# A change to a kernel

A Trainium2 kernel in Tile. Each change is traced through the code before it is run; then its result is given, and at the end why.

## The inputs

From the reference program:

~~~python
D_MODEL = 1024
BATCH = 1
SEQ = 512
DEPTH = 1
CHUNK = 64
Q_BLOCK = 128
CONV_DIM = D_MODEL // 2
CONV_WIDTH = 3
N_HEADS = 8
NOPE_DIM = 64
ROPE_DIM = 32
V_DIM = 64
Q_LORA = 384
KV_LORA = 256
ROPE_THETA = 10000.0
D_FF = 2816
PLE_DIM = 256
EPS = 1e-6
QK_DIM = NOPE_DIM + ROPE_DIM
SPLIT_SIZES = (CONV_DIM, CONV_DIM, CONV_DIM, Q_LORA, KV_LORA, ROPE_DIM, D_MODEL, D_MODEL)
N_IN = CONV_DIM * 3 + Q_LORA + KV_LORA + ROPE_DIM + 2 * D_MODEL
DEPTH_2 = 2
N_MIXERS = 3
EXPAND = 2
D_INNER = EXPAND * D_MODEL
GLA_HEADS = 4
GLA_DK = D_MODEL // GLA_HEADS
GLA_DV = D_INNER // GLA_HEADS
GLA_RANK = 16
GLA_GATE_NORM = 16.0
GLA_CHUNK = 64
DSA_HEADS = 16
DSA_HEAD_DIM = D_INNER // DSA_HEADS
IDX_HEADS = 8
IDX_DIM = 64
TOPK_MAX = 256
ATTN_SCALE = DSA_HEAD_DIM ** -0.5
INDEX_SCALE = (IDX_HEADS ** -0.5) * (IDX_DIM ** -0.5)
CONV_WIDTH_2 = 31
ROPE_THETA_2 = 500000.0
DSA_ROT_DIM = DSA_HEAD_DIM // 4
IDX_ROT_DIM = IDX_DIM // 4
ALPHA = (2 * DEPTH_2) ** 0.25
NORM_EPS = 1e-5
def setup_inputs(seed=0):
    out = dict(first_inputs(seed))
    for name, value in second_inputs(seed + 1).items():
        if name != "x":
            out[name + "_2"] = value
    return out
def setup_inputs(seed=0):
    import zlib
    import numpy as np
    out = dict(_drawn_inputs(seed))
    spreads = {}
    factors = {'g_q_lat': 8.0,
     'g_kv_lat': 7.359,
     'b_ffn_conv': 7.149,
     'gla_b_a_2': 7.194,
     'gla_gn_g_2': 8.0}
    for name, (base, spread) in spreads.items():
        noise = np.random.default_rng([zlib.crc32(name.encode()), seed]).standard_normal(out[name].shape)
        drawn = base * np.exp(spread * noise) if base else spread * noise
        out[name] = __import__('jax').numpy.asarray(drawn.astype(out[name].dtype))
    for name, factor in factors.items():
        out[name] = (out[name] * factor).astype(out[name].dtype)
    return out
~~~

## The kernel

This version passes the check below. Parts that the changes do not touch are left out, as marked.

~~~python
from contextlib import ExitStack, contextmanager
import numpy as np
import concourse.bass as bass
import concourse.tile as tile
from concourse import mybir
F32 = mybir.dt.float32
F32R = mybir.dt.float32r
I32 = mybir.dt.int32
BF16 = mybir.dt.bfloat16
U32 = mybir.dt.uint32
AF = mybir.ActivationFunctionType
OP = mybir.AluOpType
AX = mybir.AxisListType
S = 512
D = 1024
NB = 4
DC = D // 128
D_FF = 2816
FC = D_FF // 128
EPS = 1e-6
LN_EPS = 1e-5
ALPHA = 4.0 ** 0.25
QK_SCALE = 96.0 ** -0.5
ATTN_SCALE = 128.0 ** -0.5
INDEX_SCALE = (8 ** -0.5) * (64 ** -0.5)
TOPK = 128
NEG = -1.0e30
FILL = -3.0e38
FULL = slice(0, S)
HALVES = (slice(0, S // 2), slice(S // 2, S))
TAKEN = -3.3e38
AHEAD = 40
ORDER = mybir.DependencyInfo(mybir.DependencyClass.NoSync, mybir.DependencyReason.DATA)
ORDERED = "ordered"
WBUFS = 8
TMP = 6
VEC = {}
# ... lines 38 to 43 left out
NVEC = _n
CON = {}
# ... lines 46 to 50 left out
NCON = _n
# ... lines 52 to 66 left out
    i1 = np.concatenate([inv1, inv1])
# ... lines 68 to 81 left out
def program(tc, a, out, upto=99):
    nc = tc.nc
    top = ExitStack()
    wp = top.enter_context(tc.tile_pool(name="wp", bufs=4, reuse_waits="tile"))
    cp = top.enter_context(tc.tile_pool(name="cp", bufs=1, reuse_waits="tile"))
    sp = top.enter_context(tc.tile_pool(name="sp", bufs=2, reuse_waits="tile"))
    pp = top.enter_context(tc.tile_pool(name="pp", bufs=1, space=bass.MemoryType.PSUM))
    pe = nc.tensor
    class Engine:
        def __init__(self, eng):
            self.eng, self.last = eng, None
        def __getattr__(self, name):
            f = getattr(self.eng, name)
            def call(*args, **kw):
                r = f(*args, **kw).ins
                if ORDERED in self.state:
                    if self.last is not None:
                        tc.add_manual_dep(r, self.last.name, ORDER, reason="order of the program")
                    self.last = r
            return call
# ... lines 102 to 104 left out
    def ordered():
        act.last = dve.last = None
        Engine.state.add(ORDERED)
        yield
        Engine.state.clear()
    top.enter_context(tc.manual_schedule(engines={mybir.EngineType.PE}))
    BUFS = {"mm": 3, "s": 2, "t": 2, "o": 1}
    def bank(tag):
        return pp.tile([128, S], F32, name="ps_" + tag, tag=tag, bufs=BUFS[tag])
    def tmp(name, dt=F32):
        return sp.tile([128, S], dt, name=name, tag="tmp", bufs=TMP)
    def f32v(x):
        return x.bitcast(F32)
    def copy(o_, i_, scale=1.0):
        act.activation(o_, i_, AF.Copy, scale=scale)
    def sub(o_, x, y):
        dve.tensor_tensor(o_, x, y, op=OP.subtract)
    def mul(o_, x, y):
        dve.tensor_tensor(o_, x, y, op=OP.mult)
    def add(o_, x, y):
        dve.tensor_tensor(o_, x, y, op=OP.add)
    def split(hi, lo, src, g=None):
        if g is None:
            copy(hi, src)
            sub(lo, src, f32v(hi))
        else:
            copy(hi, src, scale=g)
            dve.scalar_tensor_tensor(lo, src, g, f32v(hi), op0=OP.mult, op1=OP.subtract)
    class Slab:
        def __init__(self, ap, cols):
            self.cols, self.parts = cols, []
            self.step = 512 if cols % 384 else 384
            self.raw = wp.tile([128, 1024], F32, name="raw", tag="raw", bufs=4)
            with tc.high_priority(offset=AHEAD):
                nc.sync.dma_start(self.raw[:, :cols], ap)
        def split(self, n=2):
            for c in range(len(self.parts) * self.step, self.cols, self.step)[:n]:
                n = min(self.step, self.cols - c)
                hi = wp.tile([128, 512], F32R, name="whi", tag="whi", bufs=WBUFS)
                lo = wp.tile([128, 512], F32R, name="wlo", tag="wlo", bufs=WBUFS)
                with tc.high_priority(offset=AHEAD):
                    copy(hi[:, :n], self.raw[:, c:c + n])
                    sub(lo[:, :n], self.raw[:, c:c + n], f32v(hi[:, :n]))
                self.parts.append((hi, lo))
            return self
        def __call__(self, c, m):
            i, o = c // self.step, c % self.step
            assert o + m <= self.step
            return tuple(t_[:, o:o + m] for t_ in self.parts[i])
    def slab(ap, cols):
        return Slab(ap, cols).split()
    def part(ps, w, off, xs, m=128, k0=0, k1=None, cs=FULL):
        n = len(xs)
        for k in range(k0, n if k1 is None else k1):
            hi, lo = w(off + m * k, m)
            rh, rl = (t_[:, cs] for t_ in xs[k])
            pe.matmul(ps[:m, cs], hi, rh, start=(k == 0), stop=False)
            pe.matmul(ps[:m, cs], hi, rl, start=False, stop=False)
            pe.matmul(ps[:m, cs], lo, rh, start=False, stop=(k == n - 1))
    def proj(w, off, xs, m=128, tag="mm", cs=FULL):
        ps = bank(tag)
        part(ps, w, off, xs, m, cs=cs)
        return ps[:, cs]
    def proj_abreast(tiles, xs, tags=("mm", "mm", "mm")):
        pss = [bank(tag) for tag, _ in zip(tags, tiles)]
        for k in range(len(xs)):
            for ps, (w, off, m) in zip(pss, tiles):
                part(ps, w, off, xs, m, k, k + 1)
        return pss
    def mm3(ps, terms):
        n = len(terms)
        for i, ((lh, ll), (rh, rl)) in enumerate(terms):
            pe.matmul(ps, lh, rh, start=(i == 0), stop=False)
            pe.matmul(ps, lh, rl, start=False, stop=False)
            pe.matmul(ps, ll, rh, start=False, stop=(i == n - 1))
    class Stream:
        def __init__(self, steps=()):
            self.steps = list(steps)
        def run(self, n=1):
            for _ in range(min(n, len(self.steps))):
                self.steps.pop(0)()
        def drain(self):
            self.run(len(self.steps))
    drp = top.enter_context(tc.tile_pool(name="drp", bufs=1, space=bass.MemoryType.DRAM))
    vec = cp.tile([128, NVEC], F32, name="vec")
    nc.scalar.dma_start(vec, a["vec"])
    con = cp.tile([128, CON["decay"]], F32, name="con")
    con2 = cp.tile([128, NCON - CON["inv"]], F32, name="con2")
# ... lines 193 to 195 left out
    ones = cp.tile([128, 1], F32, name="ones")
    dve.memset(ones, 1.0)
    def vcol(name, i):
        return vec[:, VEC[name] + i:VEC[name] + i + 1]
    def ccol(name, i):
        j = CON[name] - CON["inv"] + i
        return con2[:, j:j + 1]
    X = cp.tile([128, DC, S], F32, name="X")
    XH = cp.tile([128, DC, S], F32R, name="XH")
    XL = cp.tile([128, DC, S], F32R, name="XL")
    xs = [(XH[:, c, :], XL[:, c, :]) for c in range(DC)]
    class Acc:
        def __init__(self, name):
            self.t = sp.tile([128, S], F32, name="acc_" + name, tag="acc", bufs=2)
            self.begun = set()
        def begin(self, cs):
            new = not self.begun & {cs.start, "all"}
            self.begun.add("all" if cs == FULL else cs.start)
            return new
        def add(self, src, cs=FULL):
            if self.begin(cs):
                dve.tensor_copy(self.t[:, cs], src)
            else:
                add(self.t[:, cs], self.t[:, cs], src)
        def square(self, src, cs=FULL):
            if self.begin(cs):
                act.activation(self.t[:, cs], src, AF.Square)
                return lambda: None
            q = tmp("sq")[:, cs]
            act.activation(q, src, AF.Square)
            return lambda: add(self.t[:, cs], self.t[:, cs], q)
        def add_square(self, src, cs=FULL):
            self.square(src, cs)()
        def total(self, ps, c, blocks=range(NB)):
            for i, b in enumerate(blocks):
                pe.matmul(ps[:, c + i:c + i + 1], self.t[:, b * 128:(b + 1) * 128], ones, start=True, stop=True)
    def small(name, w=NB):
        return sp.tile([128, w], F32, name=name, tag=name, bufs=2)
    def rsqrt(v, name, w=NB):
        y = small(name, w)
        t = small(name + "_t", w)
        steps = [lambda: dve.tensor_scalar(y.bitcast(I32), v.bitcast(I32), 1, None, op0=OP.logical_shift_right),
                 lambda: dve.tensor_scalar(y.bitcast(I32), y.bitcast(I32), -1.0, float(0x5F3759DF), op0=OP.mult,
                                           op1=OP.add)]
        steps += [lambda: dve.scalar_tensor_tensor(t, y, -0.5, v, op0=OP.mult, op1=OP.mult),
                  lambda: mul(t, t, y),
                  lambda: dve.scalar_tensor_tensor(y, t, 1.5, y, op0=OP.add, op1=OP.mult)] * 3
        return y, steps
    def rms(acc, n, eps, name, blocks=range(NB), tag="t", steps=None):
        w = len(blocks)
        ps = bank(tag)
        acc.total(ps, 0, blocks)
        v = small(name + "_v", w)
        y, more = rsqrt(v, name, w)
        more = [lambda: dve.tensor_scalar(v, ps[:, 0:w], 1.0 / n, eps, op0=OP.mult, op1=OP.add)] + more
        if steps is None:
            run(more)
        else:
            steps += more
        return y
    def run(steps):
        for f in steps:
            f()
    def spread(*rs):
        ps = bank("t")
        cols = [r[:, b:b + 1] for r in rs for b in range(r.shape[1])]
        for b, r in enumerate(cols):
            pe.matmul(ps[:, b * 128:(b + 1) * 128], r.to_broadcast([128, 128]), ident, start=True, stop=True)
        return ps
    def seam(tail, stats, norm, fills, ws, xs_, ms=(128, 128, 128)):
        blocks = (range(0, NB // 2), range(NB // 2, NB))
        for t_ in tail:
            t_(HALVES[0])
        tail[0](HALVES[1])
        steps = []
        r = stats(blocks[0], steps)
        run(steps)
        for t_ in tail[1:]:
            t_(HALVES[1])
        for w in ws:
            w.split(1)
        ps_ = spread(*r)
        fills = list(fills)
        c0, kb = max(len(fills) - 2, 1), round(9.5 - 4 / 3 * len(fills))
        pss = [bank(tag) for tag in ("s", "s", "mm")]
        steps = []
        def some(n=1):
            run(steps[:n])
            del steps[:n]
        def chunks(cs, ps_, after):
            late = []
            for c in range(DC):
                now, then = norm(c, cs, ps_)
                for f in now:
                    f()
                    some()
                run(late)
                some()
                late = then
                after(c)
            run(late)
        def abreast(k0, k1, cs):
            for k in range(k0, k1):
                for p_, w, m in zip(pss, ws, ms):
                    part(p_, w, 0, xs_, m, k, k + 1, cs)
        def after_a(c):
            nonlocal r
            if fills:
                fills.pop(0)()
            if c == 1:
                r = stats(blocks[1], steps)
            if c0 <= c < c0 + len(ws):
                ws[c - c0].split(1)
        with ordered():
            chunks(HALVES[0], ps_, after_a)
            some(len(steps))
            abreast(0, kb, HALVES[0])
            ps_ = spread(*r)
            abreast(kb, DC, HALVES[0])
            chunks(HALVES[1], ps_, lambda c: None)
            abreast(0, DC, HALVES[1])
        return pss
    def pt_view(t_, t):
        v = t_[:, t * 128:(t + 1) * 128]
        return bass.AP(tensor=v.tensor, offset=v.offset, ap=[v.ap[0], [384, t + 1], [1, 128]])
    def pt_tiles(pool, bufs, w=1664):
        hi = pool.tile([128, w], F32R, name="pthi", tag="pthi", bufs=bufs)
        lo = pool.tile([128, w], F32R, name="ptlo", tag="ptlo", bufs=bufs)
        for t_ in (hi, lo):
            nc.gpsimd.memset(t_[:, 1408:1536].bitcast(F32), 0.0)
        return hi, lo
    def pt_terms(pt, j):
        c0 = min(j, 2) * 128
        return c0, tuple(t_[:, j * 384 + c0:j * 384 + S] for t_ in pt)
    def weighted(ps, m, vs, pt):
        for j in range(NB):
            c0, r = pt_terms(pt, j)
            vh, vl = vs[j]
            for i, (l_, r_) in enumerate(((vh, r[0]), (vh, r[1]), (vl, r[0]))):
                pe.matmul(ps[:m, c0:], l_, r_, start=(j == 0 and i == 0), stop=(j == NB - 1 and i == 2))
    def soft_exp(p_, src, scale, nb, sm):
        act.activation(p_, src, AF.Exp, bias=nb, scale=scale, accum_out=sm)
        dve.reciprocal(sm, sm)
        dve.tensor_scalar(p_, p_, sm, None, op0=OP.mult)
    def soft_t(p_, t, pt):
        n = (t + 1) * 128
        ps = bank("t")
        for j in range(t + 1):
            pe.transpose(ps[:, j * 128:(j + 1) * 128], p_[:, j * 128:(j + 1) * 128], ident)
        pv = ps[:, :n].rearrange("p (j c) -> p j c", c=128)
        hi, lo = pt_view(pt[0], t), pt_view(pt[1], t)
        copy(hi, pv)
        sub(lo, pv, f32v(hi))
    def angles(dst, pos, i):
        ang, n_ = tmp("ang"), tmp("turn")
        magic = 12582912.0
        dve.tensor_scalar(ang, pos, ccol("inv", i), None, op0=OP.mult)
        dve.tensor_scalar(n_, ang, float(np.float32(1 / (2 * np.pi))), ccol("off", i), op0=OP.mult, op1=OP.add)
        dve.tensor_scalar(n_, n_, magic, None, op0=OP.add)
        dve.tensor_scalar(n_, n_, magic, None, op0=OP.subtract)
        for c in COS_STEPS:
            dve.scalar_tensor_tensor(ang, n_, -c, ang, op0=OP.mult, op1=OP.add)
        dve.tensor_scalar(ang, ang, ccol("offpi", i), 3.1415925, op0=OP.add, op1=OP.min)
        dve.tensor_scalar(ang, ang, -3.1415925, None, op0=OP.max)
        act.activation(dst, ang, AF.Sin)
    class Emb:
        def __init__(self, name, pt_ap, w_ap):
            self.name, self.pt_ap, self.w_ap = name, pt_ap, w_ap
            self.E, self.away = None, {}
        def load(self, pool):
            self.w = {}
            self.x = []
            for k in range(2):
                pr = tmp("pr")
                nc.sync.dma_start(pr, self.pt_ap[:, k * S:(k + 1) * S])
                h_ = pool.tile([128, S], F32R, name=f"{self.name}h{k}", bufs=1)
                l_ = pool.tile([128, S], F32R, name=f"{self.name}l{k}", bufs=1)
                split(h_, l_, pr)
                self.x.append((h_, l_))
        def hold(self, pool):
            self.E = pool.tile([128, DC, S], F32, name="E" + self.name, bufs=1)
            for i, d in self.away.items():
                nc.sync.dma_start(self.E[:, i, :], d)
        def steps(self, *tiles):
            ws = {j: slab(self.w_ap[j // 2][:, j % 2 * 512:j % 2 * 512 + 512], 512)
                  for j in sorted({i // 2 for i in tiles})}
            return [lambda i=i: self.tile(i, ws[i // 2]) for i in tiles]
        def step(self, *tiles):
            run(self.steps(*tiles))
        def tile(self, i, w):
            ps = proj(w, (i % 2) * 256, self.x)
            if self.E is None:
                t_ = tmp("eaway")
                copy(t_, ps)
                self.away[i] = drp.tile([128, S], F32, name=f"{self.name}d{i}", bufs=1)
                nc.sync.dma_start(self.away[i], t_)
            else:
                copy(self.E[:, i, :], ps)
    def pool(stack, name, side=None, bufs=1):
        return stack.enter_context(tc.tile_pool(name=name, bufs=bufs, reuse_waits="tile", side=side))
    emb1 = Emb("e1", a["pT"], a["w_ple_proj"])
    emb2 = Emb("e2", a["p2T"][0], a["ple_w"][0])
    LAST, LAST_OUT = 3, 6
    FILLS = (0, 1, 2, 3, 4, 5), (), (3, 4, 5, 6), (2, 3, 4), (5, 6, 7)
# ... lines 400 to 406 left out
    for c0, c1 in ((0, 1), (1, 2), (2, 4), (4, 6), (6, 8)):
        with tc.high_priority(offset=AHEAD):
# ... lines 409 to 413 left out
    acc = Acc("x")
    for c in range(DC):
        acc.add_square(X[:, c, :])
    QNH = ap_.tile([128, 3, S], F32R, name="QNH")
    QNL = ap_.tile([128, 3, S], F32R, name="QNL")
    KVH = ap_.tile([128, 2, S], F32R, name="KVH")
    KVL = ap_.tile([128, 2, S], F32R, name="KVL")
    accq, acck = Acc("q"), Acc("kv")
    for i, ps in enumerate(proj_abreast([(lambda c, m, i=i: w_first[c // 128](128 * i, m), 0, 128)
                                         for i in range(3)], xs)):
# ... lines 424 to 426 left out
        ps = proj(slab(w_in[i], 1024), 0, xs, tag="s")
# ... lines 428 to 431 left out
    CV = [X[:, 4 + c, :] for c in range(4)]
    r_u2 = small("ru2")
    mul(r_u2, r_u, r_u)
    def latent(acc_, n, name):
        ps_ = bank("t")
        acc_.total(ps_, 0)
        v = small(name + "_v")
        dve.scalar_tensor_tensor(v, ps_[:, 0:NB], 1.0 / n, r_u2, op0=OP.mult, op1=OP.mult)
        dve.tensor_scalar(v, v, EPS, None, op0=OP.add)
        r, steps = rsqrt(v, name)
        run(steps)
        o_ = small(name + "_r")
        mul(o_, r, r_u)
        return o_
    kr = proj(slab(w_in[2], 1024), 0, xs)
    copy(rub, spread(r_u))
    rub2 = ap_.tile([128, S], F32, name="rub2")
# ... lines 449 to 464 left out
    KT, QT = ([tuple(ap_.tile([128, S], F32R, name=f"{n}{p}{par}") for p in "hl") for par in range(2)]
# ... lines 466 to 479 left out
    mkq = ap_.tile([1, 128], BF16, name="mkq")
    mkk = ap_.tile([1, 128], BF16, name="mkk")
# ... lines 482 to 487 left out
        def c_half(k0, k1):
            if k0 == 0:
                st["ps"] = bank("mm")
                st["w"] = slab(w_in[3 + 3 * c], 1024)
            part(st["ps"], st["w"], 0, xs, 128, k0, k1)
            if k1 == DC:
                st["ac"] = tmp("ac")
                copy(st["ac"], st["ps"])
# ... lines 496 to 510 left out
        def b_half(k0, k1):
            if k0 == 0:
                st["ps"] = bank("mm")
                st["w"] = slab(w_in[5 + 3 * c], 1024)
            part(st["ps"], st["w"], 0, xs, 128, k0, k1)
            if k1 == DC:
                mul(CV[c], st["ps"], CV[c])
# ... lines 518 to 523 left out
    VH = ap_.tile([128, NB, 512], F32R, name="VH")
    VL = ap_.tile([128, NB, 512], F32R, name="VL")
    wv = slab(a["w_kv_v"], 1024)
    for b in range(NB):
        ps = bank("s" if b % 2 else "mm")
# ... lines 529 to 532 left out
    OBH = m1.tile([128, 4, S], F32R, name="OBH")
    OBL = m1.tile([128, 4, S], F32R, name="OBL")
    WQ, PR, MX = {}, {}, {}
    def mla_k(p):
        ps_ = proj(slab(a["w_kv_k"][:, p * 256:(p + 1) * 256], 256), 0, kvn)
        kf = tmp("kf")
        mul(kf, ps_, rkb)
        for par in range(2):
            r = slice(64 * par, 64 * par + 64)
            split(KT[par][0][r, :], KT[par][1][r, :], kf[r, :])
    def mla_q(h):
        if h % 2 == 0:
            WQ[0] = slab(a["w_q_up"][h // 2], 768)
        ps_ = proj(WQ[0], (h % 2) * 384, qn)
        qf = tmp("qf")
        mul(qf, ps_, TO if h % 2 else TE)
        split(QT[h % 2][0], QT[h % 2][1], qf)
    def mla_s(h, t):
# ... lines 551 to 556 left out
        ps_ = bank("s")
# ... lines 558 to 564 left out
        p_ = PR[h, t] = ap_.tile([128, n], F32, name=f"p{t}", tag=f"p{t}")
        soft_exp(p_, ps_[:, :n], srq[:, t:t + 1], nb, sm)
    def mla_av(h, pt):
        ps_ = bank("o")
        par, p = h % 2, h // 2
        m = 64 * (par + 1)
        weighted(ps_, m, [(VH[:, j, p * 128:p * 128 + m], VL[:, j, p * 128:p * 128 + m]) for j in range(NB)], pt)
        o = slice(64 * par, 64 * par + 64)
        split(OBH[o, p, :], OBL[o, p, :], ps_[o, :])
# ... lines 574 to 604 left out
    CH = mx_.tile([128, 4, S], F32R, name="CH")
    CL = mx_.tile([128, 4, S], F32R, name="CL")
    M1 = my_.tile([128, DC, S], F32, name="M1")
    MH = mx_.tile([128, DC, S], F32R, name="MH")
    ML = mx_.tile([128, DC, S], F32R, name="ML")
# ... lines 610 to 615 left out
    for half, (name, src) in enumerate((("w_a_out", ca), ("w_b_out", ob))):
        for i in range(DC):
# ... lines 618 to 621 left out
            if i % 2 == 0:
                wo = slab(a[name][i // 2], 1024)
            ps = proj(wo, (i % 2) * 512, src)
            if half == 0:
                mul(M1[:, i, :], ps, g)
            else:
                mul(g, ps, g)
                add(g, g, M1[:, i, :])
                split(MH[:, i, :], ML[:, i, :], g)
    ms = [(MH[:, c, :], ML[:, c, :]) for c in range(DC)]
    for c in range(DC):
        nc.sync.dma_start(X[:, c, :], xin[:, c * S:(c + 1) * S])
    def post_norm(tail, y, acc_, gname, pre, fills, ws, xs_, ms=(128, 128, 128)):
        nacc = Acc("n") if pre else None
        sums = []
        def norm(c, cs, ps_):
            t_ = tmp("pn")[:, cs]
            x_, h_, l_ = (b_[:, c, cs] for b_ in (X, XH, XL))
            g_ = vcol(pre, c) if pre else None
            def first():
                dve.scalar_tensor_tensor(t_, y[:, c, cs], vcol(gname, c), ps_[:, HALVES[0]], op0=OP.mult, op1=OP.mult)
            def second():
                add(x_, x_, t_)
                copy(h_, x_, 1.0 if g_ is None else g_)
                if pre:
                    sums.append(nacc.square(x_, cs))
            def last():
                if g_ is None:
                    sub(l_, x_, f32v(h_))
                else:
                    dve.scalar_tensor_tensor(l_, x_, g_, f32v(h_), op0=OP.mult, op1=OP.subtract)
                if pre:
                    sums.pop(0)()
            return (first, second), (last,)
        pss = seam(tail, lambda bs, steps: [rms(acc_, D, EPS, "rp", bs, "o", steps)], norm, fills, ws, xs_, ms)
        return pss, nacc
    def rows(w_ap, i0, i1, xs_, pss=(), tags=()):
        for i, ps_ in enumerate(pss):
            yield i, ps_
        for n, i in enumerate(range(i0 + len(pss), i1)):
            yield i, proj(slab(w_ap[i], 1024), 0, xs_, tag=tags[n] if n < len(tags) else "mm")
    def tail_of(w_ap, tiles, xs_, drain, cols=1024):
        ws = [slab(w_ap[i], cols) for i in tiles]
        return [lambda cs, i=i, w=w: drain(i, proj(w, 0, xs_, cs=cs), cs) for i, w in zip(tiles, ws)]
    def first_of(w_ap):
        return [Slab(w_ap[i], 1024) for i in range(3)]
    Y = M1
    acc = Acc("y")
    def drain_o(i, ps, cs=FULL):
        acc.add_square(ps, cs)
        copy(Y[:, i, cs], ps)
    pss = proj_abreast([(slab(a["w_o"][i], 1024), 0, 128) for i in range(3)], ms)
    for i, ps in rows(a["w_o"], 0, DC - LAST, ms, pss, ("s", "s")):
        drain_o(i, ps)
    tail = tail_of(a["w_o"], range(DC - LAST, DC), ms, drain_o)
    mxs.close()
    emb1.hold(pool(phe, "ple", "right"))
    pss, acc = post_norm(tail, Y, acc, "g_mix_post", "g_ffn_pre", emb1.steps(*FILLS[0]),
                         first_of(a["w_ffn_up"]), xs)
    ph.close()
    def finish():
        for c in range(DC):
            nc.sync.dma_start(out[:, c * S:(c + 1) * S], X[:, c, :])
        top.close()
# ... lines 686 to 690 left out
    Y = fp.tile([128, DC, S], F32, name="Y")
    RU = fp.tile([128, S], F32, name="RU")
    def conv_f(i, ps_):
        s_ = fp.tile([128, S], F32, name="up", tag="up", bufs=2)
        mul(s_, ps_, RU)
        t_ = tmp("upt")
        act.activation(t_, s_, AF.Identity, bias=vcol("b_ffn", i), scale=vcol("conv_ffn", 88 + i))
        dve.scalar_tensor_tensor(t_[:, 1:], s_[:, :S - 1], vcol("conv_ffn", 44 + i), t_[:, 1:],
                                 op0=OP.mult, op1=OP.add)
        dve.scalar_tensor_tensor(t_[:, 2:], s_[:, :S - 2], vcol("conv_ffn", i), t_[:, 2:],
                                 op0=OP.mult, op1=OP.add)
        return t_
    fs, gts = {}, {}
    ups = rows(a["w_ffn_up"], 0, 2 * FC, xs, pss, ("mm", "mm", "o"))
    first = [next(ups) for _ in range(4)]
    r = rms(acc, D, EPS, "rf")
    first.append(next(ups))
    copy(RU, spread(r))
    first.append(next(ups))
    def f_tile(k):
        if k >= FC:
            return
        for j in range(2):
            i, ps_ = first.pop(0) if first else next(ups)
            t_ = conv_f(i, ps_)
            if j == 0:
                gt = t_
                act.activation(gt, gt, AF.Gelu_apprx_tanh)
        mul(t_, t_, gt)
        fs[k] = tuple(fp.tile([128, S], F32R, name="f" + n_, tag="f" + n_, bufs=9) for n_ in "hl")
        split(fs[k][0], fs[k][1], t_)
    groups = ((0, 8), (8, 15), (15, 22))
    nacc = Acc("f")
    f_tile(0)
    for gi, (k0, k1) in enumerate(groups):
# ... lines 726 to 729 left out
        n = (k1 - k0) * 128
        last = gi == len(groups) - 1
        def drain_f(i, ps, cs=FULL):
            if gi == 0:
                copy(Y[:, i, cs], ps)
            else:
                add(Y[:, i, cs], ps, Y[:, i, cs])
                if last:
                    nacc.add_square(Y[:, i, cs], cs)
        pss = proj_abreast([(slab(wd[i], n), 0, 128) for i in range(3)], fx)
        for i in range(DC - LAST if last else DC):
            drain_f(i, pss[i] if i < 3 else proj(slab(wd[i], n), 0, fx, tag="s" if i < 5 else "mm"))
    tail = tail_of(wd, range(DC - LAST, DC), fx, drain_f, n)
    pe2 = ExitStack()
    emb2.load(pool(pe2, "ple2x", "right"))
    pss, _ = post_norm(tail, Y, nacc, "g_ffn_post", None, emb1.steps(6, 7) + emb2.steps(0, 1, 2),
                       first_of(a["w_ple_gate"]), xs)
    ph.close()
    if upto < 3:
        phe.close()
        return finish()
    E_ = emb1.E
    nacc = Acc("e")
    def drain_e(i, ps, cs=FULL):
        g = tmp("pg")[:, cs]
        act.activation(g, ps, AF.Sigmoid)
        mul(E_[:, i, cs], E_[:, i, cs], g)
        nacc.add_square(E_[:, i, cs], cs)
    for i, ps in rows(a["w_ple_gate"], 0, DC - LAST, xs, pss):
        drain_e(i, ps)
    pss, _ = post_norm(tail_of(a["w_ple_gate"], range(DC - LAST, DC), xs, drain_e), E_, nacc, "g_ple_post", None,
                       emb2.steps(*FILLS[2]),
                       [Slab(a["gla_a"], 768)] + [Slab(a["gla_qk"][j], 1024) for j in range(2)],
                       xs, (96, 128, 128))
    pe2.close()
    phe.close()
    if upto < 4:
        return finish()
    def ln_ple(layer, tail, s1, s2, emb, last, fills):
        E_ = emb.E
        def stats(bs, steps):
            ps_ = bank("o")
            s1.total(ps_, 0, bs)
            s2.total(ps_, 2, bs)
            mv = small("ln_mv")
            mu, v = mv[:, 0:2], mv[:, 2:4]
            m2, v2, nm = (small("ln_" + n_, 2) for n_ in ("m2", "v", "nm"))
            r, more = rsqrt(v2, "ln_r", 2)
            steps += [lambda: dve.tensor_scalar(mv, ps_[:, 0:4], 1.0 / D, None, op0=OP.mult),
                      lambda: mul(m2, mu, mu),
                      lambda: sub(v, v, m2),
                      lambda: dve.tensor_scalar(v2, v, 0.0, LN_EPS, op0=OP.max, op1=OP.add)]
            steps += more
            steps.append(lambda: dve.scalar_tensor_tensor(nm, mu, -1.0, r, op0=OP.mult, op1=OP.mult))
            return r, nm
        def norm(c, cs, ps_):
            x_, h_, l_ = (b_[:, c, cs] for b_ in (X, XH, XL))
            t_ = tmp("pn")[:, cs]
            g_, b_ = vcol("ln_g", 8 * layer + c), vcol("ln_b", 8 * layer + c)
            def second():
                add(t_, ps_[:, HALVES[1]], t_)
                act.activation(h_, t_, AF.Identity, bias=b_, scale=g_)
                act.activation(x_, t_, AF.Identity, bias=b_, scale=g_)
            return (lambda: mul(t_, ps_[:, HALVES[0]], x_), second), (lambda: sub(l_, x_, f32v(h_)),)
        w_ap = a["ple_gate_w"][layer]
        pss = seam(tail, stats, norm, fills, first_of(w_ap), xs)
        for i, ps_ in rows(w_ap, 0, DC, xs, pss):
            g_ = tmp("pg")
            act.activation(g_, ps_, AF.Sigmoid)
            mul(g_, g_, E_[:, i, :])
            add(X[:, i, :], X[:, i, :], g_)
            if last:
                nc.sync.dma_start(out[:, i * S:(i + 1) * S], X[:, i, :])
        if not last:
            for i in range(DC):
                split(XH[:, i, :], XL[:, i, :], X[:, i, :])
    WO = {}
    def w_out(name, grp, i, ts, sums=None, cs=FULL):
        if i % 2 == 0 and cs.start == 0:
            WO[name, i] = slab(a[name][4 * grp + i // 2], 1024)
        ps_ = proj(WO[name, i - i % 2], (i % 2) * 512, ts, cs=cs)
        x_ = X[:, i, cs]
        if grp == 0:
            dve.scalar_tensor_tensor(x_, x_, ALPHA, ps_, op0=OP.mult, op1=OP.add)
        else:
            add(x_, ps_, x_)
        if sums:
            sums[0].add(x_, cs)
            sums[1].add_square(x_, cs)
    def w_out_tail(name, ts, sums):
        for i in range(DC - LAST_OUT):
            w_out(name, 3, i, ts, sums)
        return [lambda cs, i=i: w_out(name, 3, i, ts, sums, cs) for i in range(DC - LAST_OUT, DC)]
    ph = ExitStack()
    gp = pool(ph, "gla")
    gqs = ExitStack()
    gq = pool(gqs, "glaq")
    dech = gq.tile([128, 384], F32R, name="dech")
    dec = tmp("dec")[:, 0:384]
    nc.sync.dma_start(dec, a["con"][:, CON["decay"]:CON["decay"] + 384])
    copy(dech, dec)
    W2 = gq.tile([128, 1024], F32R, name="W2")
    for c in range(0, 1024, S):
        w2r = tmp("w2r")
        nc.sync.dma_start(w2r[0:96, :], a["gla_w2"][:, c:c + S])
        copy(W2[0:96, c:c + S], w2r[0:96, :])
        sub(W2[32:64, c:c + S], w2r[32:64, :], f32v(W2[32:64, c:c + S]))
    AS = gq.tile([128, S], F32R, name="AS")
    upper = gq.tile([128, 128], U32, name="upper")
    jp = gq.tile([128, 128], F32, name="jp")
# ... lines 840 to 842 left out
    for i in range(2):
        t_ = gq.tile([128, 128], F32, name=f"diag{i}")
        nc.gpsimd.memset(t_, 0.0)
        dg.append(t_)
    GH, GL, EX, VS, ZS, PTS, TS, QKS, GACC, VW = ({} for _ in range(10))
    def gla_decay(h, b):
        if b == 0:
            GH[h] = gq.tile([128, NB, 256], F32R, name="GH", tag="GH")
            GL[h] = gq.tile([128, NB, 256], F32R, name="GL", tag="GL")
        ps_ = bank("s")
        pe.matmul(ps_[:, :256], AS[0:96, b * 128:(b + 1) * 128], W2[0:96, h * 256:(h + 1) * 256],
                  start=True, stop=True)
        e_ = tmp("ge")[:, 0:256]
        act.activation(e_, ps_[:, :256], AF.Abs)
        act.activation(e_, e_, AF.Exp, scale=-1.0)
        act.activation(e_, e_, AF.Ln, bias=1.0)
        dve.scalar_tensor_tensor(e_, ps_[:, :256], 0.0, e_, op0=OP.min, op1=OP.subtract)
        split(GH[h][:, b, :], GL[h][:, b, :], e_)
    def gla_qk_keep(h, j, ps_):
        QKS[h, j] = gq.tile([128, S], F32, name="gqk", tag="gqk", bufs=4)
        copy(QKS[h, j], ps_, scale=1.0 / 16 if j < 2 else 1.0)
    def gla_qk(h, j):
        gla_qk_keep(h, j, proj(slab(a["gla_qk"][4 * h + j], 1024), 0, xs))
    def gla_exp(h, c, b):
        if (c, b) == (0, 0):
            EX[h] = []
        if b == 0:
            EX[h].append((gq.tile([128, 4, S], F32, name="ex", tag="ex", bufs=2),
                          gq.tile([128, 3, 128], F32, name="far", tag="far", bufs=2)))
        ex, far = EX[h][c]
        ps_ = bank("s")
        for i, g_ in enumerate((GH[h], GL[h])):
            pe.matmul(ps_[:, :384], g_[:, b, c * 128:(c + 1) * 128], dech, start=(i == 0), stop=(i == 1))
        bl = slice(b * 128, (b + 1) * 128)
        act.activation(ex[:, 0:3, bl], ps_[:, :384].rearrange("p (a b) -> p a b", a=3), AF.Exp)
        act.activation(ex[:, 3, bl], ps_[:, 0:128], AF.Exp, scale=-1.0)
        if b < NB - 1:
            return
        q_, k_ = QKS[h, c], QKS[h, 2 + c]
        tot = gq.tile([128, 2], F32, name="tot", tag="tot", bufs=2)
        for i in range(2):
            dve.tensor_copy(tot[:, i:i + 1], ex[:, 2, (i + 1) * 128 + 127:(i + 1) * 128 + 128])
        mul(ex[:, 0, :], ex[:, 0, :], k_)
        mul(ex[:, 1, :], ex[:, 1, :], k_)
        mul(ex[:, 2, :], ex[:, 2, :], q_)
        mul(ex[:, 3, :], ex[:, 3, :], q_)
        q2, q3 = ex[:, 2, 256:384], ex[:, 2, 384:512]
        dve.tensor_scalar(far[:, 0, :], q2, tot[:, 0:1], None, op0=OP.mult)
        dve.tensor_scalar(far[:, 2, :], q3, tot[:, 1:2], None, op0=OP.mult)
        dve.tensor_scalar(far[:, 1, :], far[:, 2, :], tot[:, 0:1], None, op0=OP.mult)
    def gla_v(h, b):
        if b == 0:
            VS[h] = tuple(gp.tile([128, NB, S], F32R, name="gv" + n_, tag="gv" + n_) for n_ in "hl")
            VW[0] = [slab(a["gla_v"][4 * h + k], 1024) for k in range(4)]
        vh, vl = VS[h]
        ps_ = bank("mm")
        bl = slice(b * 128, (b + 1) * 128)
        mm3(ps_, [((xs[k][0][:, bl], xs[k][1][:, bl]),
                   VW[0][k // 2](k % 2 * 512, 512)) for k in range(DC)])
        split(vh[:, b, :], vl[:, b, :], ps_)
    def gla_z(h, i):
        if i == 0:
            ZS[h] = gp.tile([128, 4, S], F32, name="gz", tag="gz")
        ps_ = proj(slab(a["gla_z"][4 * h + i], 1024), 0, xs)
        act.activation(ZS[h][:, i, :], ps_, AF.Silu)
# ... lines 908 to 911 left out
        ps_ = bank("t")
# ... lines 913 to 930 left out
    def gla_av(h, vc):
        vh, vl = VS[h]
        ps_ = bank("o" if vc % 2 else "s")
        vb = slice(vc * 128, (vc + 1) * 128)
        weighted(ps_, 128, [(vh[:, j, vb], vl[:, j, vb]) for j in range(NB)], PTS[h])
        if vc == 0:
            GACC[h] = Acc("o")
        GACC[h].add_square(ps_)
        dve.scalar_tensor_tensor(ZS[h][:, vc, :], ps_, vcol("gn_g", 4 * h + vc), ZS[h][:, vc, :],
                                 op0=OP.mult, op1=OP.mult)
    def gla_norm(h, rb):
        th, tl = (t_[:, :].rearrange("p (a b) -> p a b", a=4) for t_ in PTS[h])
        os_ = ZS[h]
        for vc in range(4):
            mul(os_[:, vc, :], rb, os_[:, vc, :])
            split(th[:, vc, :], tl[:, vc, :], os_[:, vc, :])
        TS[h] = [(th[:, c, :], tl[:, c, :]) for c in range(4)]
    act.activation(AS[0:96, :], pss[0][0:96, :], AF.Identity, bias=ccol("a_one", 0)[0:96, :], scale=1.0)
    sub(AS[64:96, :], pss[0][64:96, :], f32v(AS[64:96, :]))
    gla_qk_keep(0, 0, pss[1])
    gla_qk_keep(0, 1, pss[2])
    gla_qk(0, 2)
    gla_decay(0, 0)
    gla_decay(0, 1)
    gla_qk(0, 3)
    gla_decay(0, 2)
    gla_decay(0, 3)
    back = Stream(lambda c=c, b=b: gla_exp(0, c, b) for c in range(2) for b in range(NB))
    for b in range(NB):
        gla_v(0, b)
# ... lines 961 to 1030 left out
    IC = ip.tile([128, S], F32, name="IC")
    IS = ip.tile([128, S], F32, name="IS")
    RC = dp.tile([128, S], F32, name="RC")
    RS = dp.tile([32, S], F32, name="RS")
# ... lines 1035 to 1044 left out
    def rope_idx(ps_):
        t_, u_ = tmp("ixr"), tmp("ixu")
        dve.stream_shuffle(u_, ps_, ixm)
        mul(t_, ps_, IC)
        mul(u_, u_, IS)
        add(t_, t_, u_)
        return t_
    def rope_head(ps_, hi, lo):
        t_, u_ = tmp("hr"), tmp("hu")[0:32, :]
        dve.stream_shuffle(u_, ps_[0:32, :], swm)
        mul(t_, ps_, RC)
        mul(u_, u_, RS)
        add(t_[0:32, :], t_[0:32, :], u_)
        split(hi, lo, t_)
    KIH = ip.tile([128, S], F32R, name="KIH")
    KIL = ip.tile([128, S], F32R, name="KIL")
    VH = dp.tile([128, NB, 128], F32R, name="dvh")
    VL = dp.tile([128, NB, 128], F32R, name="dvl")
    WI = ip.tile([128, NB, 8], F32, name="WI")
    KH = dp.tile([128, S], F32R, name="dkh")
    KL = dp.tile([128, S], F32R, name="dkl")
    SC = [dp.tile([128, 128 * (t + 1)], F32, name=f"SC{t}") for t in range(NB)]
    QS, ZD, QR = {}, {}, {}
    def dsa_z(h):
        ps_ = proj(slab(dw[7 + 2 * h], 1024), 0, xs)
        ZD[h] = zp.tile([128, S], F32, name=f"dz{h}")
        act.activation(ZD[h], ps_, AF.Silu)
    def dsa_q(h):
        qh = zp.tile([128, S], F32R, name="dqh", tag="dqh", bufs=2)
        ql = zp.tile([128, S], F32R, name="dql", tag="dql", bufs=2)
        rope_head(proj(slab(dw[6 + 2 * h], 1024), 0, xs), qh, ql)
        QS[h] = (qh, ql)
    pss = proj_abreast([(slab(dw[i], 1024), 0, 128) for i in range(3)], xs)
    split(KIH, KIL, rope_idx(pss[0]))
    QR[0] = pss[1], pss[2]
    wv = ip.tile([128, 1088], F32, name="wvi")
    nc.sync.dma_start(wv, a["dsa_vw"])
    wv = wv[:, :].rearrange("p (k c) -> p k c", k=DC)
    def dsa_v(b):
        ps_ = bank("sots"[b])
        for k in range(DC):
            pe.matmul(ps_[:, :136], X[:, k, b * 128:(b + 1) * 128], wv[:, k, :], start=(k == 0), stop=(k == DC - 1))
        split(VH[:, b, :], VL[:, b, :], ps_[:, 0:128])
        dve.tensor_scalar(WI[:, b, :], ps_[:, 128:136], INDEX_SCALE, None, op0=OP.mult)
    def idx_stack(h, r_):
        st = ip.tile([128, S], F32R, name="qst", tag="qst", bufs=2)
        a0, b0 = 64 * (h % 2), 64 - 64 * (h % 2)
        copy(st[a0:a0 + 64, :], r_[a0:a0 + 64, :])
        sub(st[b0:b0 + 64, :], r_[a0:a0 + 64, :], f32v(st[a0:a0 + 64, :]))
        return st
# ... lines 1095 to 1124 left out
    MK = SC
# ... lines 1126 to 1129 left out
    for t in range(1, NB):
# ... lines 1131 to 1134 left out
        wk[t] = ip.tile([128, n], F32, name=f"wk{t}")
    def topk_round(t):
        m8 = ip.tile([128, 8], F32, name="m8", tag="m8", bufs=4)
        dve.max(m8, cur[t])
        dve.match_replace(wk[t], m8, cur[t], TAKEN)
        cur[t] = wk[t]
    ROUNDS = TOPK // 8
# ... lines 1142 to 1160 left out
    HG = 4
    def dsa_s(h, t):
# ... lines 1163 to 1168 left out
        ps_ = bank("s")
        mm3(ps_[:, :n], [((qh[:, bl], ql[:, bl]), (KH[:, :n], KL[:, :n]))])
        n = (t + 1) * 128
        p_ = PR[h, t] = tp.tile([128, n], F32, name=f"dp{t}", tag=f"dp{t}")
# ... lines 1173 to 1175 left out
    def dsa_av(h, pt):
        ps_ = bank("o")
        weighted(ps_, 128, [(VH[:, j, :], VL[:, j, :]) for j in range(NB)], pt)
        mul(ZD[h], ps_, ZD[h])
    PR, MX = {}, {}
# ... lines 1181 to 1184 left out
    ts = None
    fill = Stream()
    rest = Stream(lambda h=h: dsa_z(h) for h in range(13, 16))
    for h in range(16):
# ... lines 1189 to 1207 left out
        if h % HG == HG - 1:
            fill.drain()
            ts = []
            for j in range(h - HG + 1, h + 1):
                th = tp.tile([128, S], F32R, name="dth", tag="dth", bufs=HG)
                tl = tp.tile([128, S], F32R, name="dtl", tag="dtl", bufs=HG)
# ... lines 1214 to 1223 left out
    tail = w_out_tail("dsa_w_out", ts, sums)
# ... lines 1225 to 1232 left out
COS_STEPS = (_C1, _C2, _C3, _C4)
def _tiles(w, m=128):
    k, n = w.shape
    return np.ascontiguousarray(
        w.reshape(k // 128, 128, n // m, m).transpose(2, 1, 0, 3).reshape(n // m, 128, k // 128 * m))
def _pairs(w, n):
    t = _tiles(w)
    return np.ascontiguousarray(t.reshape(t.shape[0] // n, n, 128, -1).transpose(0, 2, 1, 3).reshape(
        t.shape[0] // n, 128, -1))
def _moving(w, k=2, m=512):
    n = w.shape[0] // 128
    return np.ascontiguousarray(
        w.reshape(n // k, k, 128, w.shape[1] // m, m).transpose(3, 0, 2, 1, 4).reshape(-1, 128, k * m))
def _cols(v):
    return np.asarray(v).reshape(-1, 128).T
# ... lines 1248 to 1280 left out
    o["w_ffn_up"] = _tiles(i["w_ffn_up"][0][:, fo])
    o["w_ffn_down"] = _tiles(i["w_ffn_down"][0])
    o["w_ple_proj"] = _pairs(i["w_ple_proj"][0], 4)
    o["w_ple_gate"] = _tiles(i["w_ple_gate"][0])
# ... lines 1285 to 1287 left out
    o["gla_qk"] = _tiles(g[:, qk])
# ... lines 1289 to 1293 left out
    o["gla_a"] = _tiles(ga, 96)[0]
# ... lines 1295 to 1322 left out
def kernel(**inputs):
# ... lines 1324 to 1327 left out
    aps = {k[3:]: nc.dram_tensor(k, v.shape, mybir.dt.from_np(v.dtype), kind="ExternalInput").ap()
           for k, v in arrays.items()}
    o = nc.dram_tensor("out_0", (128, DC * S), F32, kind="ExternalOutput").ap()
# ... lines 1331 to 1336 left out
~~~

## The check

Each version is built for the chip and then run in the instruction-level simulator with its race detector on. The run must end, and the outputs must be finite and agree with the reference within bounds. A version can fail by a data race, a semaphore race, a deadlock, NaN or inf, wrong values, a read of memory that it has not written, or a refusal by the build. The simulator fills memory that was never written with NaN and refuses most reads of bytes that still belong to an earlier tile. Tile gives a tile its slot at its first write; tiles of one tag take their slots in the order in which the code first writes them, while other ready work may be reordered; a deadlock over slots is found when the kernel is built. The race detector takes semaphore waits and drains, with what follows from them, as order. Queue order serves between TensorE's matmuls and transposes, except in the row-tile case below; on another engine it does not order a compute instruction's write after an earlier compute instruction's read, whatever the distance. It also counts as data races, when nothing orders them, two engines on one PSUM bank and 32-partition quadrant, reads included; two matmuls from different row tiles of one tiling mode into one bank and quadrant; and two Pool instructions in which different Q7 cores both read or both write the same 16 partitions, the cores being counted from each operand's start partition. A wait on an engine's compute instruction covers its earlier compute instructions. Most reads of SBUF or PSUM bytes last written under another tensor's name are refused, padding included.

## Change 1, to the kernel above

~~~diff
--- before.py
+++ after.py
@@ -138,15 +138,18 @@
             with tc.high_priority(offset=AHEAD):
                 nc.sync.dma_start(self.raw[:, :cols], ap)
         def split(self, n=2):
-            for c in range(len(self.parts) * self.step, self.cols, self.step)[:n]:
-                n = min(self.step, self.cols - c)
-                hi = wp.tile([128, 512], F32R, name="whi", tag="whi", bufs=WBUFS)
-                lo = wp.tile([128, 512], F32R, name="wlo", tag="wlo", bufs=WBUFS)
+            for _ in range(min(n, -(-self.cols // self.step) - len(self.parts))):
                 with tc.high_priority(offset=AHEAD):
-                    copy(hi[:, :n], self.raw[:, c:c + n])
-                    sub(lo[:, :n], self.raw[:, c:c + n], f32v(hi[:, :n]))
-                self.parts.append((hi, lo))
+                    self.part()()
             return self
+        def part(self):
+            c = len(self.parts) * self.step
+            n = min(self.step, self.cols - c)
+            hi = wp.tile([128, 512], F32R, name="whi", tag="whi", bufs=WBUFS)
+            lo = wp.tile([128, 512], F32R, name="wlo", tag="wlo", bufs=WBUFS)
+            self.parts.append((hi, lo))
+            copy(hi[:, :n], self.raw[:, c:c + n])
+            return lambda: sub(lo[:, :n], self.raw[:, c:c + n], f32v(hi[:, :n]))
         def __call__(self, c, m):
             i, o = c // self.step, c % self.step
             assert o + m <= self.step
@@ -262,7 +265,7 @@
         for b, r in enumerate(cols):
             pe.matmul(ps[:, b * 128:(b + 1) * 128], r.to_broadcast([128, 128]), ident, start=True, stop=True)
         return ps
-    def seam(tail, stats, norm, fills, ws, xs_, ms=(128, 128, 128)):
+    def seam(tail, stats, norm, fills, ws, nxt, xs_, ms=(128, 128, 128)):
         blocks = (range(0, NB // 2), range(NB // 2, NB))
         for t_ in tail:
             t_(HALVES[0])
@@ -272,11 +275,13 @@
         run(steps)
         for t_ in tail[1:]:
             t_(HALVES[1])
-        for w in ws:
-            w.split(1)
+        for n in range(2):
+            for w in ws[:3 - n]:
+                w.split(1)
+        late_parts = {3: ws[2], 6: nxt, 7: nxt}
         ps_ = spread(*r)
         fills = list(fills)
-        c0, kb = max(len(fills) - 2, 1), round(9.5 - 4 / 3 * len(fills))
+        kb = round(9.5 - 4 / 3 * len(fills))
         pss = [bank(tag) for tag in ("s", "s", "mm")]
         steps = []
         def some(n=1):
@@ -291,8 +296,7 @@
                     some()
                 run(late)
                 some()
-                late = then
-                after(c)
+                late = then + after(c)
             run(late)
         def abreast(k0, k1, cs):
             for k in range(k0, k1):
@@ -304,15 +308,14 @@
                 fills.pop(0)()
             if c == 1:
                 r = stats(blocks[1], steps)
-            if c0 <= c < c0 + len(ws):
-                ws[c - c0].split(1)
+            return (late_parts[c].part(),) if c in late_parts else ()
         with ordered():
             chunks(HALVES[0], ps_, after_a)
             some(len(steps))
             abreast(0, kb, HALVES[0])
             ps_ = spread(*r)
             abreast(kb, DC, HALVES[0])
-            chunks(HALVES[1], ps_, lambda c: None)
+            chunks(HALVES[1], ps_, lambda c: ())
             abreast(0, DC, HALVES[1])
         return pss
     def pt_view(t_, t):
@@ -631,7 +634,7 @@
     ms = [(MH[:, c, :], ML[:, c, :]) for c in range(DC)]
     for c in range(DC):
         nc.sync.dma_start(X[:, c, :], xin[:, c * S:(c + 1) * S])
-    def post_norm(tail, y, acc_, gname, pre, fills, ws, xs_, ms=(128, 128, 128)):
+    def post_norm(tail, y, acc_, gname, pre, fills, ws, nxt, xs_, ms=(128, 128, 128)):
         nacc = Acc("n") if pre else None
         sums = []
         def norm(c, cs, ps_):
@@ -653,18 +656,19 @@
                 if pre:
                     sums.pop(0)()
             return (first, second), (last,)
-        pss = seam(tail, lambda bs, steps: [rms(acc_, D, EPS, "rp", bs, "o", steps)], norm, fills, ws, xs_, ms)
+        pss = seam(tail, lambda bs, steps: [rms(acc_, D, EPS, "rp", bs, "o", steps)], norm, fills, ws, nxt, xs_, ms)
         return pss, nacc
-    def rows(w_ap, i0, i1, xs_, pss=(), tags=()):
+    def rows(w_ap, i0, i1, xs_, pss=(), tags=(), pre=None):
         for i, ps_ in enumerate(pss):
             yield i, ps_
         for n, i in enumerate(range(i0 + len(pss), i1)):
-            yield i, proj(slab(w_ap[i], 1024), 0, xs_, tag=tags[n] if n < len(tags) else "mm")
+            yield i, proj(pre if pre and n == 0 else slab(w_ap[i], 1024), 0, xs_, tag=tags[n] if n < len(tags) else "mm")
     def tail_of(w_ap, tiles, xs_, drain, cols=1024):
         ws = [slab(w_ap[i], cols) for i in tiles]
         return [lambda cs, i=i, w=w: drain(i, proj(w, 0, xs_, cs=cs), cs) for i, w in zip(tiles, ws)]
     def first_of(w_ap):
-        return [Slab(w_ap[i], 1024) for i in range(3)]
+        ws = [Slab(w_ap[i], 1024) for i in range(4)]
+        return ws[:3], ws[3]
     Y = M1
     acc = Acc("y")
     def drain_o(i, ps, cs=FULL):
@@ -676,8 +680,9 @@
     tail = tail_of(a["w_o"], range(DC - LAST, DC), ms, drain_o)
     mxs.close()
     emb1.hold(pool(phe, "ple", "right"))
-    pss, acc = post_norm(tail, Y, acc, "g_mix_post", "g_ffn_pre", emb1.steps(*FILLS[0]),
-                         first_of(a["w_ffn_up"]), xs)
+    fills = emb1.steps(*FILLS[0])
+    ws, nxt = first_of(a["w_ffn_up"])
+    pss, acc = post_norm(tail, Y, acc, "g_mix_post", "g_ffn_pre", fills, ws, nxt, xs)
     ph.close()
     def finish():
         for c in range(DC):
@@ -701,7 +706,7 @@
                                  op0=OP.mult, op1=OP.add)
         return t_
     fs, gts = {}, {}
-    ups = rows(a["w_ffn_up"], 0, 2 * FC, xs, pss, ("mm", "mm", "o"))
+    ups = rows(a["w_ffn_up"], 0, 2 * FC, xs, pss, ("mm", "mm", "o"), nxt)
     first = [next(ups) for _ in range(4)]
     r = rms(acc, D, EPS, "rf")
     first.append(next(ups))
@@ -742,8 +747,9 @@
     tail = tail_of(wd, range(DC - LAST, DC), fx, drain_f, n)
     pe2 = ExitStack()
     emb2.load(pool(pe2, "ple2x", "right"))
-    pss, _ = post_norm(tail, Y, nacc, "g_ffn_post", None, emb1.steps(6, 7) + emb2.steps(0, 1, 2),
-                       first_of(a["w_ple_gate"]), xs)
+    fills = emb1.steps(6, 7) + emb2.steps(0, 1, 2)
+    ws, nxt = first_of(a["w_ple_gate"])
+    pss, _ = post_norm(tail, Y, nacc, "g_ffn_post", None, fills, ws, nxt, xs)
     ph.close()
     if upto < 3:
         phe.close()
@@ -755,12 +761,13 @@
         act.activation(g, ps, AF.Sigmoid)
         mul(E_[:, i, cs], E_[:, i, cs], g)
         nacc.add_square(E_[:, i, cs], cs)
-    for i, ps in rows(a["w_ple_gate"], 0, DC - LAST, xs, pss):
+    for i, ps in rows(a["w_ple_gate"], 0, DC - LAST, xs, pss, (), nxt):
         drain_e(i, ps)
-    pss, _ = post_norm(tail_of(a["w_ple_gate"], range(DC - LAST, DC), xs, drain_e), E_, nacc, "g_ple_post", None,
-                       emb2.steps(*FILLS[2]),
-                       [Slab(a["gla_a"], 768)] + [Slab(a["gla_qk"][j], 1024) for j in range(2)],
-                       xs, (96, 128, 128))
+    tail = tail_of(a["w_ple_gate"], range(DC - LAST, DC), xs, drain_e)
+    fills = emb2.steps(*FILLS[2])
+    ws = [Slab(a["gla_a"], 768)] + [Slab(a["gla_qk"][j], 1024) for j in range(3)]
+    qk_next = ws.pop()
+    pss, _ = post_norm(tail, E_, nacc, "g_ple_post", None, fills, ws, qk_next, xs, (96, 128, 128))
     pe2.close()
     phe.close()
     if upto < 4:
@@ -792,8 +799,9 @@
                 act.activation(x_, t_, AF.Identity, bias=b_, scale=g_)
             return (lambda: mul(t_, ps_[:, HALVES[0]], x_), second), (lambda: sub(l_, x_, f32v(h_)),)
         w_ap = a["ple_gate_w"][layer]
-        pss = seam(tail, stats, norm, fills, first_of(w_ap), xs)
-        for i, ps_ in rows(w_ap, 0, DC, xs, pss):
+        ws, nxt = first_of(w_ap)
+        pss = seam(tail, stats, norm, fills, ws, nxt, xs)
+        for i, ps_ in rows(w_ap, 0, DC, xs, pss, (), nxt):
             g_ = tmp("pg")
             act.activation(g_, ps_, AF.Sigmoid)
             mul(g_, g_, E_[:, i, :])
@@ -805,9 +813,10 @@
                 split(XH[:, i, :], XL[:, i, :], X[:, i, :])
     WO = {}
     def w_out(name, grp, i, ts, sums=None, cs=FULL):
-        if i % 2 == 0 and cs.start == 0:
-            WO[name, i] = slab(a[name][4 * grp + i // 2], 1024)
-        ps_ = proj(WO[name, i - i % 2], (i % 2) * 512, ts, cs=cs)
+        key = name, 4 * grp + i // 2
+        if key not in WO:
+            WO[key] = slab(a[name][key[1]], 1024)
+        ps_ = proj(WO[key], (i % 2) * 512, ts, cs=cs)
         x_ = X[:, i, cs]
         if grp == 0:
             dve.scalar_tensor_tensor(x_, x_, ALPHA, ps_, op0=OP.mult, op1=OP.add)
@@ -819,6 +828,8 @@
     def w_out_tail(name, ts, sums):
         for i in range(DC - LAST_OUT):
             w_out(name, 3, i, ts, sums)
+        for j in range((DC - LAST_OUT + 1) // 2, DC // 2):
+            WO[name, 12 + j] = slab(a[name][12 + j], 1024)
         return [lambda cs, i=i: w_out(name, 3, i, ts, sums, cs) for i in range(DC - LAST_OUT, DC)]
     ph = ExitStack()
     gp = pool(ph, "gla")
@@ -861,8 +872,8 @@
     def gla_qk_keep(h, j, ps_):
         QKS[h, j] = gq.tile([128, S], F32, name="gqk", tag="gqk", bufs=4)
         copy(QKS[h, j], ps_, scale=1.0 / 16 if j < 2 else 1.0)
-    def gla_qk(h, j):
-        gla_qk_keep(h, j, proj(slab(a["gla_qk"][4 * h + j], 1024), 0, xs))
+    def gla_qk(h, j, w=None):
+        gla_qk_keep(h, j, proj(w or slab(a["gla_qk"][4 * h + j], 1024), 0, xs))
     def gla_exp(h, c, b):
         if (c, b) == (0, 0):
             EX[h] = []
@@ -949,7 +960,7 @@
     sub(AS[64:96, :], pss[0][64:96, :], f32v(AS[64:96, :]))
     gla_qk_keep(0, 0, pss[1])
     gla_qk_keep(0, 1, pss[2])
-    gla_qk(0, 2)
+    gla_qk(0, 2, qk_next)
     gla_decay(0, 0)
     gla_decay(0, 1)
     gla_qk(0, 3)
~~~

### Trace

1. Hunks in order.
- `Slab.split` now loops over `self.part()()`. The new `part` appends (hi, lo), issues the ACT copy and returns the DVE subtract. Tags `whi`, `wlo` (8 slots each) and `raw` (4).
- `seam` gains `nxt`. Five parts are split before `spread`, then `late_parts = {3: ws[2], 6: nxt, 7: nxt}` inside the ordered block. `c0` goes; `late = then + after(c)`.
- `post_norm` passes `nxt`; `rows` gains `pre`; `first_of` makes four slabs.
- The call sites evaluate `fills` before the slabs; the GLA seam pops the fourth slab as `qk_next`.
- `w_out` keys by `(name, 4*grp + i//2)`; `w_out_tail` preloads slabs; `gla_qk` takes `w`.

2. Arithmetic of `split`. For 1024 columns, 1024 % 384 = 256, so the step is 512 and there are 2 parts. For 896 (last w_down group, 7*128) the step is 512 with parts 512 and 384. For 768 the step is 384 with 2 parts. For 512 and 256 there is one part. `-(-cols // step) - len(parts)` gives those counts, and `c = len(self.parts) * self.step` is taken before the append. The range copied into `hi` equals the range subtracted into `lo`. The method `part` and the outer function `part` do not collide: one is an attribute, the other a local name.

3. Types in `chunks`. `norm` returns `(last,)` in `post_norm` and a one-lambda tuple in `ln_ple`; `after_a` returns a tuple in both branches, and the second pass uses `lambda c: ()`. Tuple plus tuple is legal, and `run` iterates it. The part taken at c=3 has its subtract run at c=4, after that chunk's `now`. The part taken at c=7 has its subtract run by the final `run(late)`. Is any `lo` read before its subtract? `abreast(0, kb, HALVES[0])` comes after `chunks` ends, and `nxt` is read only after `seam` returns, so all eight pairs have their writes in program order before the first matmul on them.

4. Can `whi`/`wlo` deadlock? In the first seam, `tail_of` makes 3 slabs, 6 parts. `emb1.steps(0..5)` makes j = 0, 1, 2 at one part each, so 9 in all; the ninth waits for a tail part. Then five `ws` parts are written. The tail matmuls all precede `spread` in PE order and read none of `ws`, so the tail's slots come back: 3 + 5 = 8, full.
The part at c=3 needs a ninth slot. Fills 0 and 1 use slab j=0 and were issued at c=0 and c=1, so one slot is free. At c=6 slab 1 is finished (fills 2, 3 at c=2, 3). At c=7 slab 2 is finished (fills 4, 5 at c=4, 5). The end state is 6 for `ws` plus 2 for `nxt`, exactly 8.

5. The second seam: `emb1.steps(6, 7)` is one slab and `emb2.steps(0, 1, 2)` two. Slab frees fall after c=1, c=3 and c=4, against demands at 3, 6, 7. The third: tiles 3, 4, 5, 6 give j = 1, 2, 3, freed after c=0, c=2, c=3. The FILLS entries with three tiles, (2,3,4) and (5,6,7), need two slabs each: 2 + 5 = 7, so c=3 takes the eighth slot, and c=6 and c=7 take those freed by c=2. The calls of `ln_ple` are in unprinted lines, so which entry goes where is not shown; both entries fit.

6. Could the ordered chain close a cycle with a slot wait? The ACT copy at c=3 waits for PE fill matmuls of c=0 and c=1. Those need `mm` banks: `pss` holds one of three, and the fills rotate over two, each drained by an ACT copy issued in the same `after_a`, hence earlier than the c=3 copy in the chain. The DVE subtract at c=4 waits for the same fill matmuls and for the hi copy. PE at c=4 does not need those new parts. No edge goes back.

7. `raw` has four slots. `first_of` now takes four: w0, w1, w2, nxt. Does something need a fifth raw before `nxt` is split? The fills were slabbed before `first_of`, so no `Slab` is built in the chunks. But `w_out` in a tail used to build slabs inside `seam`, after `first_of`; with four raws held, a tail slab would wait on raws released only after the tail. The new loop in `w_out_tail` covers this: with `LAST_OUT` = 6, i = 0, 1 use key 12, and `range((8 - 6 + 1) // 2, 4)` is 1, 2, 3, so keys 13, 14, 15. Tail tiles 2..7 ask for i//2 = 1, 2, 3. All are present.

8. whi use of that preload: key 12 takes two parts, keys 13 to 15 take six, total 8. The matmuls of i = 0, 1 come earlier in PE order than the tail, so the two embedding parts that follow take key 12's slots, and the five `ws` parts take the tail's. Same shape as step 4.

9. Keys of `w_out`. Earlier a group overwrote `WO[name, i]`; now the group is in the key, 4*grp + i//2 running 0..15, so no stale slab of another group is hit. The column offset `(i % 2) * 512` over four k-tiles matches a 1024-column slab.

10. Indices of the prefetch. `first_of` gives `w_ap[3]` as `nxt`; `rows` at n=0 asks for i = 0 + len(pss) = 3. For w_ffn_up, w_ple_gate (0 to 5) and the layer gates this is the same tile. `Slab` has no `__len__` or `__bool__`, so `pre and n == 0` and `w or slab(...)` take the slab. `qk_next` is `gla_qk[2]`, and `gla_qk(0, 2, ...)` would read 4*0 + 2 = 2. `ws` after `pop` is gla_a, qk0, qk1, in line with `ms` = (96, 128, 128). gla_a at k=4 is offset 384, part 1, offset 0; its assertion holds.

11. Is there a new engine pair on a bank or buffer? No bank tag changes. The late copy reads `raw`, written by DMA, and writes `whi`; the subtract reads PSUM nowhere. Tile generates the semaphores for these tiles, and ORDER edges only add to the order. A later high-priority slab cannot overtake `nxt` in a tag, since tiles of one tag are first written in code order; it then waits for `ws` parts released by the last `abreast`, which needs only XH, XL and the parts.

12. `kb`: 6 fills give round(1.5) = 2, 5 give 3, 4 give 4, 3 give round(5.5) = 6. All lie within 0..8, and the part covering k >= 4 of `ws[2]` exists since c=3. Pool sizes are unchanged, so space does not move.

13. Weighing. No fault was found. The riskiest access is the write of `nxt`'s second part at c=7, which needs the eighth slot; it is closed by the last embedding fill, at c=5 at the latest. The `raw` squeeze is closed by the preload in `w_out_tail`. The remaining doubt lies in the unprinted calls around `ln_ple`. The forecast is a pass.

Verdict before the run: it passes the check (chance of passing: 88 in 100).

### Result

The version passed the check.

## Why change 1 passed

A near version deadlocked:

~~~text
DeadlockException: Deadlock detected!
Tile raw_3175 (needed by I-3176, InstDMACopy from kernel.py::139) is waiting for a slot of tag 'raw' (without tag= or offset=, a tile's tag is its name) of pool 'wp' (bufs=4); all of that tag's slots are held by raw_3167, raw_3169, raw_3171, raw_3173.
If the tiles on a line above must be live at the same time, raise bufs= for their tag or give some of them another tag.
  line 1337, in kernel: with tile.TileContext(nc) as tc:
~~~

From that version to this one (the hunks that bear on the fault; one other is left out):

~~~diff
--- before.py
+++ after.py
@@ -681,6 +681,7 @@
     mxs.close()
     emb1.hold(pool(phe, "ple", "right"))
+    fills = emb1.steps(*FILLS[0])
     ws, nxt = first_of(a["w_ffn_up"])
-    pss, acc = post_norm(tail, Y, acc, "g_mix_post", "g_ffn_pre", emb1.steps(*FILLS[0]), ws, nxt, xs)
+    pss, acc = post_norm(tail, Y, acc, "g_mix_post", "g_ffn_pre", fills, ws, nxt, xs)
     ph.close()
     def finish():
@@ -747,6 +748,7 @@
     pe2 = ExitStack()
     emb2.load(pool(pe2, "ple2x", "right"))
+    fills = emb1.steps(6, 7) + emb2.steps(0, 1, 2)
     ws, nxt = first_of(a["w_ple_gate"])
-    pss, _ = post_norm(tail, Y, nacc, "g_ffn_post", None, emb1.steps(6, 7) + emb2.steps(0, 1, 2), ws, nxt, xs)
+    pss, _ = post_norm(tail, Y, nacc, "g_ffn_post", None, fills, ws, nxt, xs)
     ph.close()
     if upto < 3:
@@ -812,7 +814,8 @@
     WO = {}
     def w_out(name, grp, i, ts, sums=None, cs=FULL):
-        if i % 2 == 0 and cs.start == 0:
-            WO[name, i] = slab(a[name][4 * grp + i // 2], 1024)
-        ps_ = proj(WO[name, i - i % 2], (i % 2) * 512, ts, cs=cs)
+        key = name, 4 * grp + i // 2
+        if key not in WO:
+            WO[key] = slab(a[name][key[1]], 1024)
+        ps_ = proj(WO[key], (i % 2) * 512, ts, cs=cs)
         x_ = X[:, i, cs]
         if grp == 0:
@@ -826,4 +829,6 @@
         for i in range(DC - LAST_OUT):
             w_out(name, 3, i, ts, sums)
+        for j in range((DC - LAST_OUT + 1) // 2, DC // 2):
+            WO[name, 12 + j] = slab(a[name][12 + j], 1024)
         return [lambda cs, i=i: w_out(name, 3, i, ts, sums, cs) for i in range(DC - LAST_OUT, DC)]
     ph = ExitStack()
~~~

The tightest resource is tag `raw` with `bufs=4`. `first_of` now makes four unsplit slabs, `[Slab(w_ap[i], 1024) for i in range(4)]`, and a slab frees its slot only after its last part is split, inside `seam`. So no other slab may be started and split between `first_of` and the first release of one of those slots.

The near version broke this. It called `first_of(a["w_ffn_up"])` and only then evaluated `emb1.steps(*FILLS[0])` as an argument, so an embedding slab needed a fifth `raw`. Its parts also come earlier in `whi` order than those of the four holders, and tiles of one tag are first written in code order, so the holders could not be split first.

The message names `raw_3175` waiting on `raw_3167` to `raw_3173`: four evenly spaced tiles, then the fifth. It does not name the seam; the w_ffn_up one is likely, being first in code. The w_ple_gate seam had the same order. In `ln_ple`, the old `w_out` would have built a slab in the tail, after `first_of` (not run to that point).

The passing version evaluates `fills` before `first_of`, and `w_out_tail` preloads keys 13 to 15. The earlier kernel evaluated the fills first and held only three slabs, leaving one slot. The rule comes from the message and the code.

On a chip. No chip run of this version is shown, and a pass in the simulator leaves that open.

The trace in hindsight. The forecast was right. Step 7 decided it: four `raw` slots held by `first_of`, fills slabbed beforehand, and the `w_out_tail` preload covering i//2 = 1, 2, 3. That is the very cycle the near version met. Steps 4 and 5 rightly count the eight `whi`/`wlo` pairs: 3 + 5 = 8 in the first seam, with embedding slabs freed in time for c=3, 6 and 7. On recount, one statement is false: step 6 lets `pss` hold one of the three `mm` banks while the fills run. Its tile gets a slot only at its first write, in `abreast` after the chunks, so the fills rotate over all three banks; the conclusion of step 6 stands. The part of step 5 on the calls of `ln_ple` rested on unprinted lines; the pass settles that doubt for the build.

To carry over. When a prefetch makes one more tile of a tag live across a section, until all `bufs` slots are held, check every later first write of that tag before the first release, including those hidden in argument evaluation order and in deferred lambdas.
